# A change to a kernel

A Trainium2 kernel in raw Bass. Each change is traced through the code before it is run; then its result is given, and at the end why.

## The inputs

From the reference program:

~~~python
D_MODEL = 1024
BATCH = 1
SEQ = 256
DEPTH = 4
N_MIXERS = 3
FOX_HEADS = 16
FOX_HEAD_DIM = D_MODEL // FOX_HEADS
Q_BLOCK = 128
S5_GROUP = 16
S5_GROUPS = D_MODEL // S5_GROUP
S5_STATE = 64
SCAN_CHUNK = 128
POOL_WINDOWS = (2, 4, 8, 16)
POOL_GROUP = D_MODEL // len(POOL_WINDOWS)
D_FF = ((8 * D_MODEL + 3 * 256 - 1) // (3 * 256)) * 256
DN_ALPHA = (2.0 * DEPTH) ** 0.25
DN_BETA = (8.0 * DEPTH) ** -0.25
LN_EPS = 1e-5
N_FOX = (DEPTH + 2) // 3
N_S5 = (DEPTH + 1) // 3
N_POOL = DEPTH // 3
kernel_name = "fox_s5_pool_interleaved_deepnorm"
_drawn_inputs = setup_inputs
def setup_inputs(seed: int = 0) -> dict:
    key = jax.random.key(seed)
    ks = jax.random.split(key, 32)
    f32 = jnp.float32
    def nrm(k, shape, sc):
        return jax.random.normal(k, shape, f32) * sc
    d = D_MODEL
    a_im_base = math.pi * jnp.arange(S5_STATE, dtype=f32)
    return {
        "x": nrm(ks[0], (BATCH, SEQ, d), 1.0),
        "ln_g": 1.0 + nrm(ks[1], (DEPTH, 2, d), 0.02),
        "ln_b": nrm(ks[2], (DEPTH, 2, d), 0.02),
        "fox_w_qkv": nrm(ks[3], (N_FOX, d, 3 * d), d ** -0.5),
        "fox_w_f": nrm(ks[4], (N_FOX, d, FOX_HEADS), 0.1 * d ** -0.5),
        "fox_b_f": jax.random.uniform(ks[5], (N_FOX, FOX_HEADS), f32, 1.0, 6.0),
        "fox_w_o": nrm(ks[6], (N_FOX, d, d), DN_BETA * d ** -0.5),
        "s5_w_in": nrm(ks[7], (N_S5, d, d), d ** -0.5),
        "s5_a_re": -0.5 + nrm(ks[8], (N_S5, S5_GROUPS, S5_STATE), 0.01),
        "s5_a_im": a_im_base + nrm(ks[9], (N_S5, S5_GROUPS, S5_STATE), 0.01),
        "s5_log_dt": jax.random.uniform(ks[10], (N_S5, S5_GROUPS), f32, math.log(1e-3), math.log(1e-1)),
        "s5_b_re": nrm(ks[11], (N_S5, S5_GROUPS, S5_STATE, S5_GROUP), (2 * S5_GROUP) ** -0.5),
        "s5_b_im": nrm(ks[12], (N_S5, S5_GROUPS, S5_STATE, S5_GROUP), (2 * S5_GROUP) ** -0.5),
        "s5_c_re": nrm(ks[13], (N_S5, S5_GROUPS, S5_GROUP, S5_STATE), S5_STATE ** -0.5),
        "s5_c_im": nrm(ks[14], (N_S5, S5_GROUPS, S5_GROUP, S5_STATE), S5_STATE ** -0.5),
        "s5_d": nrm(ks[15], (N_S5, d), 1.0),
        "s5_w_glu": nrm(ks[16], (N_S5, d, 2 * d), DN_BETA * d ** -0.5),
        "s5_b_glu": nrm(ks[17], (N_S5, 2 * d), 0.02),
        "pool_w_in": nrm(ks[18], (N_POOL, d, d), d ** -0.5),
        "pool_w_grp": nrm(ks[19], (N_POOL, len(POOL_WINDOWS), POOL_GROUP, POOL_GROUP), POOL_GROUP ** -0.5),
        "pool_scale": 1.0 + nrm(ks[20], (N_POOL, d), 0.02),
        "pool_w_out": nrm(ks[21], (N_POOL, d, d), DN_BETA * d ** -0.5),
        "ffn_w1": nrm(ks[22], (DEPTH, d, D_FF), d ** -0.5),
        "ffn_w3": nrm(ks[23], (DEPTH, d, D_FF), d ** -0.5),
        "ffn_w2": nrm(ks[24], (DEPTH, D_FF, d), DN_BETA * D_FF ** -0.5),
    }
def setup_inputs(seed=0):
    import zlib
    import numpy as np
    out = dict(_drawn_inputs(seed))
    spreads = {}
    factors = {'fox_w_f': 37.087,
     's5_a_re': 64.0,
     's5_a_im': 64.0,
     's5_log_dt': 64.0,
     's5_b_re': 64.0,
     's5_b_im': 64.0,
     's5_c_re': 64.0,
     's5_c_im': 64.0,
     's5_b_glu': 28.294,
     'pool_scale': 76.324}
    for name, (base, spread) in spreads.items():
        noise = np.random.default_rng([zlib.crc32(name.encode()), seed]).standard_normal(out[name].shape)
        drawn = base * np.exp(spread * noise) if base else spread * noise
        out[name] = __import__('jax').numpy.asarray(drawn.astype(out[name].dtype))
    for name, factor in factors.items():
        out[name] = (out[name] * factor).astype(out[name].dtype)
    return out
~~~

## The kernel

This version passes the check below. Parts that the changes do not touch are left out, as marked.

~~~python
from contextlib import ExitStack
import numpy as np
import concourse.bass as bass
from concourse import mybir
F32 = mybir.dt.float32
F32R = mybir.dt.float32r
I32 = mybir.dt.int32
ALU = mybir.AluOpType
ACT = mybir.ActivationFunctionType
AX_X = mybir.AxisListType.X
P = 128
SEQ = 256
D = 1024
KC = D // P
TM = SEQ // P
HALF = 512
DEPTH = 4
D_FF = 2816
FCH = D_FF // P
HEADS, HD = 16, 64
# ... lines 21 to 25 left out
ALPHA = (2.0 * DEPTH) ** 0.25
LN_EPS = 1e-5
NEG = -1.0e30
RAW = 4
SPL = 4
# ... lines 31 to 36 stand in the diff
T_FFN = 3 * FCH
MIXERS = ("fox", "s5", "pool", "fox")
MIX_TILES = {"fox": T_FOX, "s5": T_S5, "pool": T_POOL}
# ... lines 40 to 47 left out
C_N = C_ID16 + GC
WIN_EDGE = SEQ
WIN_N = WIN_EDGE + P
# ... lines 51 to 55 left out
def constants():
# ... lines 57 to 67 left out
    for w, win in enumerate(WINDOWS):
        at = C_N + w * WIN_N
# ... lines 70 to 76 left out
def build(nc, t, layers=DEPTH, last_ffn=True):
    starts = []
    at = 0
    for l in range(layers):
        starts.append(at)
        at += MIX_TILES[MIXERS[l]] + T_FFN
    n_tiles = at
    n_ln = 2 * layers
    F0, S0 = starts[0] + T_FOX, starts[1]
# ... lines 86 to 91 stand in the diff
        place, before, held = [], [], {}
        for c in range(n_tiles):
            if c == QA_OUT:
                order = order[:2] + more[2:] + order[2:]
            if c == CT_LEFT:
                order = [p for p in order if p in first]
            if c == G0:
                order = first
            if c == CT_IN:
# ... lines 101 to 106 stand in the diff
            place.append(p)
            before.append(held.get(p))
            held[p] = c
        for c in (QA_OUT + 2, QA_OUT + 3, CT_IN, CT_IN + 1, CT_IN + 2, CT_IN + 3):
            before[c] = None
        return place, before
    place, before = ring()
    with ExitStack() as ctx:
        def sb(name, shape, dt=F32):
            return ctx.enter_context(nc.sbuf_tensor(name, shape, dt))
        def sem(name):
            return ctx.enter_context(nc.semaphore(name))
        def overlay(*specs):
            with ExitStack() as inner:
                return [inner.enter_context(nc.sbuf_tensor(n, s, d)) for n, s, d in specs]
        bank = [ctx.enter_context(nc.psum_tensor(f"bank{i}", [P, HALF], F32)) for i in range(8)]
# ... lines 123 to 137 left out
        raw = sb("raw", [P, RAW, D])
        whi = sb("whi", [P, SPL, D], F32R)
        wlo = sb("wlo", [P, SPL, D], F32R)
        x_tm = sb("x_tm", [P, TM, D])
# ... lines 142 to 149 left out
        silu = sb("silu", [P, SEQ])
        hval = sb("hval", [P, SEQ])
        with ExitStack() as inner:
            hhi = inner.enter_context(nc.sbuf_tensor("hhi", [P, 2, SEQ], F32R))
            hlo = inner.enter_context(nc.sbuf_tensor("hlo", [P, 2, SEQ], F32R))
        zg, = overlay(("zg", [HEADS, 4, SEQ], F32))
        sc_last, = overlay(("sc_last", [P, 2, 3 * P], F32))
        turn_sb = sb("turn_sb", [P, 2, HALF])
        _, h3hi, h3lo, h4hi, h4lo = overlay(("below_h3", [P, D], F32), ("h3hi", [P, SEQ], F32R), ("h3lo", [P, SEQ], F32R),
                                            ("h4hi", [P, SEQ], F32R), ("h4lo", [P, SEQ], F32R))
# ... lines 160 to 165 stand in the diff
                return h3hi[:, :], h3lo[:, :]
            if c == FCH - 1:
                return h4hi[:, :], h4lo[:, :]
            return hhi[:, c % 2, :], hlo[:, c % 2, :]
        ohi, olo = overlay(("ohi", [P, KC, SEQ], F32R), ("olo", [P, KC, SEQ], F32R))
        cosT, sinT = overlay(("cosT", [P, GROUPS, NBLK], F32), ("sinT", [P, GROUPS, NBLK], F32))
        sb("held", [P, 2 * KC * SEQ])
        ka, vt, sc, pT, ones, wf_hi, wf_lo = overlay(
            ("ka", [KQ, HEADS, SEQ], F32), ("vt", [P, TM, D], F32),
            ("sc", [P, 2, 3 * P], F32), ("pT", [P, 2, 3 * P], F32), ("ones", [HEADS, SEQ], F32),
            ("wf_hi", [P, KC, HEADS], F32R), ("wf_lo", [P, KC, HEADS], F32R))
        BT = sb("BT", [P, GROUPS, P])
        _, qa_first = overlay(("below_qa_first", [P, EXT * D], F32), ("qa_first", [KQ, HEADS, SEQ], F32))
# ... lines 179 to 185 left out
        def ahead_at(l, step):
            return AHEAD if l > 0 else min(step // 3, 2) if step < PAIRS else min(2 + step - PAIRS, AHEAD)
        ext_hi, ext_lo = ext[:, :, 0, :], ext[:, :, 1, :]
# ... lines 189 to 204 stand in the diff
            return toepA[:, g, :] if g < GROUPS // 2 else BT[:, g - GROUPS // 4, :]
        def after_fox(n):
            return n >= 0 and n % 2 == 0 and MIXERS[n // 2] == "fox"
# ... lines 208 to 224 left out
        raw_landed = [sem(f"raw_landed{i}") for i in range(RAW)]
        w_hi, w_lo, w_used = sem("w_hi"), sem("w_lo"), sem("w_used")
        small_landed, cst_landed, prm_landed, id_landed = sem("small_landed"), sem("cst_landed"), sem("prm_landed"), sem("id_landed")
        qa0_rows = sem("qa0_rows")
        wfhi_sb, wflo_sb, gate_c, mag_ready = sem("wfhi_sb"), sem("wflo_sb"), sem("gate_c"), sem("mag_ready")
        later_landed, x_landed, bglu_landed = sem("later_landed"), [sem("x0_landed"), sem("x1_landed")], sem("bglu_landed")
        ones_set, bhi_sb, blo_sb = sem("ones_set"), sem("bhi_sb"), sem("blo_sb")
        acc_read = sem("acc_read")
        sub_done, zeros_set = sem("sub_done"), sem("zeros_set")
        var_ready, std_ready = sem("var_ready"), sem("std_ready")
        xn_ready = [sem("xn0_ready"), sem("xn1_ready")]
        up_ps, hT_ps = sem("up_ps"), sem("hT_ps")
        xnT_ready, xhi_ready, xT_ready = sem("xnT_ready"), sem("xhi_ready"), sem("xT_ready")
        gb_landed = sem("gb_landed")
# ... lines 239 to 244 stand in the diff
        v_sb, q_sb, k_sb = sem("v_sb"), sem("q_sb"), sem("k_sb")
        s_ps, s_sb, e_sb, p_sb = sem("s_ps"), sem("s_sb"), sem("e_sb"), sem("p_sb")
        pT_ps, pT_sb, o_ps, ohi_sb, olo_sb = sem("pT_ps"), sem("pT_sb"), sem("o_ps"), sem("ohi_sb"), sem("olo_sb")
        prm_act, prm_dve = sem("prm_act"), sem("prm_dve")
        lam_ready, zz_ready, bc_scaled, b0_copied, turns = sem("lam_ready"), sem("zz_ready"), sem("bc_scaled"), sem("b0_copied"), sem("turns")
        wb_ps, bt_sb, bt_made, m_ps, m_sb, m_d, m_st, zero_st, tables = (
            sem(n) for n in ("wb_ps", "bt_sb", "bt_made", "m_ps", "m_sb", "m_d", "m_st", "zero_st", "tables"))
        u_ps, ug0_sb, ug1_sb = sem("u_ps"), sem("ug0_sb"), sem("ug1_sb")
        tp_ld = [sem(f"tp_ld{j}") for j in range(4)]
        u0_sb, u1_sb, uT_ps, uT_sb = sem("u0_sb"), sem("u1_sb"), sem("uT_ps"), sem("uT_sb")
        u2_ld = [sem("u2_ld0"), sem("u2_ld1")]
        by_n_ps, by_n_sb, by_n_sw = sem("by_n_ps"), sem("by_n_sb"), sem("by_n_sw")
        st_ps, st_sb, sw_ps, rot_sb, g_sb, gw_ps, hs_sb = (sem(n) for n in ("st_ps", "st_sb", "sw_ps", "rot_sb", "g_sb", "gw_ps", "hs_sb"))
        y_ps, y_sb, yT_ps, yhi_sb, ylo_sb = (sem(n) for n in ("y_ps", "y_sb", "yT_ps", "yhi_sb", "ylo_sb"))
        glu_ps, sig_sb = sem("glu_ps"), sem("sig_sb")
        win_landed, uh_ps, uh_sb = sem("win_landed"), sem("uh_ps"), sem("uh_sb")
        pool_ps, phi_sb, plo_sb = sem("pool_ps"), sem("phi_sb"), sem("plo_sb")
        pg_ps, zhi_sb, zlo_sb = sem("pg_ps"), sem("zhi_sb"), sem("zlo_sb")
# ... lines 263 to 301 left out
        def _(sp):
            sp.dma_start(cst[:, 0:P], t["consts"][:, 0:P]).then_inc(id_landed, 16)
            sp.dma_start(x_tm[:, 0, :], t["x"][0:P, :]).then_inc(x_landed[0], 16)
            for c in range(RAW):
# ... lines 306 to 308 left out
                if c == 1:
                    sp.dma_start(cst[:, P:], t["consts"][:, P:C_N]).then_inc(cst_landed, 16)
                    for dst, src in FIRST:
                        sp.dma_start(dst, src).then_inc(small_landed, 16)
            def toep_load(j):
                dst = toepA[:, 16 * j:16 * j + 16, :] if j < 2 else BT[:, 16 * (j - 1):16 * (j - 1) + 16, :]
                sp.dma_start(dst, t["toep"][:, j * 2 * D:(j + 1) * 2 * D].rearrange("p (g n) -> p g n", g=16)).then_inc(tp_ld[j], 16)
            def u_moves(h):
                sp.wait_ge(u1_sb, h + 1)
                for j in (2 * h, 2 * h + 1):
                    sp.dma_start(U2[32 * j + 16:32 * j + 32, :, :], u_tm[:, 1, 256 * j:256 * j + 256]).then_inc(u2_ld[h], 16)
            def toep_moves(T0):
                sp.wait_ge(m_st, 16 * 64)
                sp.wait_ge(w_used, T0 + KC)
                toep_load(0)
                toep_load(1)
                for j in (2, 3):
                    sp.wait_ge(by_n_ps, j)
                    toep_load(j)
                sp.wait_ge(by_n_ps, 4)
                for r in range(4):
# ... lines 330 to 340 stand in the diff
                    if MIXERS[l] == "pool" and at in range(MIX_TILES["pool"]):
# ... lines 342 to 351 stand in the diff
                    h, k = (c - T1) // 4, T1 + 2 * ((c - T1) % 4)
                    sp.dma_start(raw[:, c % RAW, :].rearrange("p (k d) -> p k d", k=2),
                                 t["w"][k:k + 2, :, h * HALF:(h + 1) * HALF].rearrange("k p d -> p k d")).then_inc(raw_landed[c % RAW], 16)
                else:
                    sp.dma_start(raw[:, c % RAW, :], t["w"][tile_at(c)]).then_inc(raw_landed[c % RAW], 16)
                if c == T1 + 4 + RAW:
                    u_moves(0)
                if c == T1 + KC + RAW - 1:
                    u_moves(1)
                    toep_moves(T1)
            sp.wait_ge(out_ready[1], 1)
            sp.dma_start(t["out"][P:SEQ, 0:HALF], x_tm[:, 1, 0:HALF]).then_inc(stored, 16)
        @block.gpsimd
        def _(pool):
            pool.wait_ge(cst_landed, 16)
            own = [0]
            def step(ins):
                own[0] += 1
                ins.then_inc(pool_own, 1)
                pool.wait_ge(pool_own, own[0])
            TT = nc.gpsimd.tensor_tensor
# ... lines 373 to 380 left out
            def s5_parameters():
# ... lines 382 to 414 left out
                step(TT(mag8[:, :], r(4), r(4), ALU.mult))
                nc.gpsimd.memset(r(31)[:, 0:1], 0.0).then_inc(lam_ready, 1)
            def s5_turns():
                pool.wait_ge(w_used, CT_LEFT)
# ... lines 419 to 421 left out
                step(TS(prm[:, 1, :], prm[:, 1, :], sgn, None, ALU.mult))
                nc.gpsimd.memset(cosT[:, :, 0:1], 1.0)
# ... lines 424 to 430 stand in the diff
                        bc = lambda v: v[:, gs].unsqueeze(2).to_broadcast([P, n_g, k])
                        e1, e2 = (slot[0][:, i * HALF:i * HALF + n_g * k].rearrange("p (g n) -> p g n", g=n_g) for i in range(2))
                        cmul(cosT[:, gs, k:2 * k], sinT[:, gs, k:2 * k], cosT[:, gs, 0:k], sinT[:, gs, 0:k], bc(a[0]), bc(a[1]), e1, e2)
                    if 2 * k < NBLK:
# ... lines 435 to 440 stand in the diff
                if kind == "fox":
                    if l > 0:
# ... lines 443 to 446 left out
                    if l == 0 and layers > 1:
                        s5_parameters()
                        step(nc.gpsimd.memset(slot[2][:, 0:D], 0.0))
                        for k in range(8):
                            pool.dma_start(t["toep"][:, k * D:(k + 1) * D], slot[2][:, 0:D]).then_inc(zero_st, 16)
                        pool.wait_ge(zero_st, 16 * 8)
                for k in range(2):
# ... lines 454 to 457 left out
                    if kind == "s5" and k == 1 and "pool" in MIXERS[:layers]:
# ... lines 459 to 461 left out
                    if n == 1 and layers > 1:
                        s5_turns()
                        for h in range(2):
                            pool.wait_ge(m_d, h + 1)
# ... lines 466 to 471 stand in the diff
            nxt = [0]
            own = [0]
            def step(ins):
                own[0] += 1
                ins.then_inc(act_own, 1)
                act.wait_ge(act_own, own[0])
            def hi(c):
                act.wait_ge(raw_landed[c % RAW], 16 * (c // RAW + 1))
                if before[c] is not None:
                    act.wait_ge(w_used, before[c] + 1)
                if c in (QA_OUT + 2, QA_OUT + 3):
                    act.wait_ge(s_ps, HEADS)
                if c == FAR:
# ... lines 485 to 491 stand in the diff
                    nxt[0] += 1
            def high(n, m, b):
                act.wait_ge(xnT_ready, nth(n, m, b))
                nc.scalar.activation(xhi[:, 2 * b:2 * b + 2, m * P:(m + 1) * P],
                                     xn_at(n, m, b).rearrange("p (k t) -> p k t", k=2), ACT.Copy).then_inc(xhi_ready, 1)
# ... lines 497 to 504 left out
            def m_half(h):
                for i in range(2):
                    act.wait_ge(m_ps, 2 * h + i + 1)
                    nc.scalar.copy(Msb[h][:, 4 * i:4 * i + 4, :], m_bank(h, i)[:, :].rearrange("p (g n) -> p g n", g=4)).then_inc(m_sb, 1)
# ... lines 509 to 530 left out
            def ffn(l, n):
                T0 = starts[l] + MIX_TILES[MIXERS[l]]
                E0 = FCH * l
                L = AHEAD if l > 0 else 0
                top = T0 + T_FFN + (AHEAD - 1 if l > 0 else 1)
                def split_to(c):
                    hi_to(min(c, top))
                def silu_half(m):
                    nc.scalar.activation(silu[:, :].rearrange("p (c f) -> p c f", c=2),
                                         up_half(n, m)[:, :].rearrange("p (c a f) -> p c a f", c=2, a=2)[:, :, 0, :], ACT.Silu).then_inc(silu_ready, 1)
# ... lines 541 to 563 stand in the diff
                act.wait_ge(h_ready, E0 + 1)
                silu_half(1)
                h_half(0)
                split_to(T0 + 6)
                h_half(1)
                if s5_here:
                    act.wait_ge(bc_scaled, 1)
                    nc.scalar.copy(BTs[:, :, STEP - 1, :], BA).then_inc(b0_copied, 1)
                for c in range(2, FCH):
# ... lines 573 to 578 left out
            def fox(l, f):
# ... lines 580 to 582 left out
                nc.scalar.activation(wf_hi[:, :, :], wf[:, f, :, :], ACT.Copy).then_inc(wfhi_sb, 1)
# ... lines 584 to 793 left out
            act.dma_start(t["out"][0:P, :], x_tm[:, 0, :]).then_inc(stored, 16)
            act.wait_ge(out_ready[1], 2)
            act.dma_start(t["out"][P:SEQ, HALF:D], x_tm[:, 1, HALF:D]).then_inc(stored, 16)
            act.wait_ge(stored, 16 * 3)
        @block.vector
        def _(dve):
# ... lines 800 to 802 left out
            def step(ins):
                own[0] += 1
                ins.then_inc(dve_own, 1)
                dve.wait_ge(dve_own, own[0])
            def mark(ins):
                own[0] += 1
                ins.then_inc(dve_own, 1)
            def marked():
# ... lines 811 to 817 stand in the diff
                    nxt[0] += 1
            def residual(n, m, j, src):
                if n > 0:
                    dve.wait_ge(xn_ready[m], 2 * n)
                cols = slice(j * HALF, (j + 1) * HALF)
# ... lines 823 to 828 stand in the diff
                mark(V.bn_stats(stats[:, j, :], x_tm[:, m, j * HALF:(j + 1) * HALF]))
            def low(n, m, b):
                dve.wait_ge(xhi_ready, nth(n, m, b) if n >= 0 else opened(m, b))
                pair, cols = slice(2 * b, 2 * b + 2), slice(m * P, (m + 1) * P)
                V.tensor_tensor(xlo[:, pair, cols], xn_at(n, m, b).rearrange("p (k t) -> p k t", k=2),
                                xhi[:, pair, cols].bitcast(F32), ALU.subtract).then_inc(xT_ready, 1)
            def opening():
                for i, (m, b) in enumerate(opening_order):
                    low(-1, m, b)
                    if i in (1, 5, 7):
                        lo_to((1, 5, 7).index(i))
            def ln(n, last_tile, ahead, glu=None, between=False):
# ... lines 841 to 854 left out
                def centred(m, j):
                    dve.wait_ge(var_ready, 2 * n + m + 1)
                    cols = slice(j * HALF, (j + 1) * HALF)
# ... lines 858 to 861 left out
                def shifted(m, j):
                    marked()
                    cols = slice(j * HALF, (j + 1) * HALF)
# ... lines 865 to 905 left out
            def ffn(l, n):
                T0 = starts[l] + MIX_TILES[MIXERS[l]]
                E0 = FCH * l
                L = AHEAD if l > 0 else 0
                top = T0 + T_FFN + (AHEAD - 1 if l > 0 else 1)
# ... lines 911 to 914 left out
                def split_to(c):
                    lo_to(min(c, top))
# ... lines 917 to 920 left out
                def gate_half(m):
                    dve.wait_ge(silu_ready, E0 + m + 1)
                    V.tensor_tensor(h_tm[m].rearrange("p (c f) -> p c f", c=2), up_half(n, m)[:, :].rearrange("p (c a f) -> p c a f", c=2, a=2)[:, :, 1, :],
                                    silu[:, :].rearrange("p (c f) -> p c f", c=2), ALU.mult).then_inc(h_ready, 1)
                def h_low(m):
                    dve.wait_ge(hhi_ready, E0 + m + 1)
                    cols = slice(m * P, (m + 1) * P)
# ... lines 928 to 941 stand in the diff
                    gate(c)
                    split_to(u + 4 + L)
                    if c < FCH - 1:
                        table_piece()
                    gate_lo(c)
# ... lines 947 to 956 stand in the diff
                h_low(0)
                scale(5)
                split_to(T0 + 6)
                h_low(1)
                scale(6)
                for c in range(2, FCH):
                    chunk(c)
# ... lines 964 to 966 left out
            def fox(l, f):
# ... lines 968 to 972 left out
                V.tensor_tensor(wf_lo[:, :, :], wf[:, f, :, :], wf_hi[:, :, :].bitcast(F32), ALU.subtract).then_inc(wflo_sb, 1)
# ... lines 974 to 1099 left out
            def s5_scale(part):
# ... lines 1101 to 1103 left out
                TT = V.tensor_tensor
# ... lines 1105 to 1129 left out
            def s5_tables(i):
# ... lines 1131 to 1138 left out
                TT = V.tensor_tensor
# ... lines 1140 to 1306 left out
        def _(pe):
            mm = nc.tensor.matmul
# ... lines 1309 to 1342 left out
            def tm_half(c, m, a_hi, a_lo, banks, first, last=False, lo_ready=None):
                cols = slice(m * P, (m + 1) * P)
# ... lines 1345 to 1353 left out
            def tm(c, a_hi, a_lo, banks, first, last, done=None):
                for m in range(TM):
                    ins = tm_half(c, m, a_hi, a_lo, banks, first, last)
                    if done is not None:
                        done(m, ins)
                return ins
# ... lines 1360 to 1378 left out
            def tm_end(n, acts, ready, banks=bank[0:4], swap=0, late=False):
                def product(i, b, lo_act, lo_w, stop=False):
                    c, a_hi, a_lo = acts[i]
                    cols, half = slice(b // 2 * P, (b // 2 + 1) * P), slice((b + swap) % 2 * HALF, ((b + swap) % 2 + 1) * HALF)
# ... lines 1383 to 1409 left out
            def used(ins):
                ins.then_inc(w_used, 1)
# ... lines 1412 to 1432 left out
            def four_tiles(T0, n, m):
# ... lines 1434 to 1442 left out
                def low(b):
# ... lines 1444 to 1461 left out
            def four_more(T0, m, out):
                w = (whi, wlo) if place[T0] == 0 else (ext_hi, ext_lo)
                out = out[:, :].rearrange("p (i f) -> p i f", i=4)
                cols = slice(m * P, (m + 1) * P)
                def product(kc, x, w, start=False, stop=False):
                    return mm(out, x[:, kc, cols], w[:, 0:4, kc * P:(kc + 1) * P], start=start, stop=stop)
                pe.wait_ge(w_hi, T0 + 4)
# ... lines 1469 to 1471 left out
                pe.wait_ge(w_lo, T0 + 4)
# ... lines 1473 to 1475 left out
            def ffn(l, n):
                T0 = starts[l] + MIX_TILES[MIXERS[l]]
                E0 = FCH * l
                acc = bank[0:4]
                def h_turned(m):
                    pe.wait_ge(h_ready, E0 + m + 1)
                    for c in range(2):
# ... lines 1483 to 1503 stand in the diff
                    for i in range(2):
                        if b >= 1:
# ... lines 1506 to 1509 left out
                s5_here = l == 0 and layers > 1
                pe.wait_ge(w_lo, T0 + 4)
                four_tiles(T0, n, 0).then_inc(up_ps, 1)
                four_tiles(T0, n, 1).then_inc(w_used, 4)
                h_turned(0)
# ... lines 1515 to 1526 stand in the diff
                    if s5_here and c == FCH - 2:
                        m_half(0)
                down(FCH - 4)
# ... lines 1530 to 1536 stand in the diff
                E1, E2 = PAIRS * f, HEADS * f
                def gate_logits():
                    pe.wait_ge(xT_ready, 8 * (n + 1) + 8 if n >= 0 else 8)
                    pe.wait_ge(wflo_sb, f + 1)
                    for kc in range(KC):
                        mm(bank[4][0:HEADS, 0:SEQ], wf_hi[:, kc, :], xhi[:, kc, :], start=(kc == 0), stop=False)
                        mm(bank[4][0:HEADS, 0:SEQ], wf_hi[:, kc, :], xlo[:, kc, :], start=False, stop=False)
                        ins = mm(bank[4][0:HEADS, 0:SEQ], wf_lo[:, kc, :], xhi[:, kc, :], start=False, stop=(kc == KC - 1))
                    ins.then_inc(gate_ps, 1)
                if n < 0:
                    used(tm_first(T0, bank[0:4]))
                    for c in range(1, KC):
                        pe.wait_ge(w_lo, T0 + c + 1)
# ... lines 1550 to 1571 left out
                acc = acc_banks("fox")
# ... lines 1573 to 1602 left out
                def outputs(p):
# ... lines 1604 to 1606 left out
                    for s in range(2):
                        h = 2 * p + s
                        pe.wait_ge(pT_sb, E2 + h + 1)
                        dst = slice(s * HD, (s + 1) * HD)
# ... lines 1611 to 1649 left out
            def s5(l, n):
                T0 = starts[l]
                def u_half(i, m, ready=False):
                    h, t = i // 4, T0 + i
                    dst, cols = bank[2 * h + m][:, :], slice(m * P, (m + 1) * P)
# ... lines 1655 to 1688 left out
                def states(j):
# ... lines 1690 to 1694 left out
                    for q in range(4):
                        at = j // 2 * HALF + q * P
# ... lines 1697 to 1814 left out
            def poolmix(l, n):
                T0 = starts[l]
                def pooled(p):
                    q, at = p // 2, (3 - p) * WIN_N
                    pe.wait_ge(uh_sb, 2 * q + 2)
                    for e in range(2):
                        cols = slice((2 * (p % 2) + e) * P, (2 * (p % 2) + e + 1) * P)
# ... lines 1822 to 1884 left out
def _pack(w):
# ... lines 1886 to 1888 left out
    def tm(a, kc):
        tiles.append(a[kc * P:(kc + 1) * P, :])
# ... lines 1891 to 1966 left out
~~~

## The check

Each version is built for the chip and then run in the instruction-level simulator with its race detector on. The run must end, and the outputs must be finite and agree with the reference within bounds. A version can fail by a data race, a semaphore race, a deadlock, NaN or inf, wrong values, a read of memory that it has not written, or a refusal by the build. The simulator fills memory that was never written with NaN and refuses most reads of bytes that still belong to an earlier tile.

## Change 1, to the kernel above

~~~diff
--- before.py
+++ after.py
@@ -31,6 +31,7 @@
 EXT = 4
 AHEAD = 4
 LAST = 3
+SEVEN = 8
 T_FOX = KC + 2 * PAIRS + KC
 T_S5 = KC + 2 * KC
 T_POOL = KC + 2 + KC
@@ -86,6 +87,18 @@
     G0, F1 = S0 + KC, S0 + T_S5
     QA_OUT, CT_LEFT, FAR, CT_IN = F0 - 4, F0 + 6, S0 + 1, F1 - 8
     SKIPS = (starts[2] - 40, starts[2] + 12, starts[3] + 12)
+    def up_at(l, c):
+        if l > 0 and c < FCH - 3:
+            return 2 * c if c < 2 else 6 * (c // 2) - 2 + 2 * (c % 2)
+        return 2 * c if c < 3 else 3 * c - 1 if c < FCH - 2 else 2 * c + FCH - 4
+    def down_at(l, c):
+        if l > 0 and c < 2 * SEVEN:
+            return 6 * (c // 2) + 8 + c % 2
+        if l > 0 and c < FCH - 4:
+            return 6 * SEVEN + 6 + c - 2 * SEVEN
+        return 6 + c if c < 2 else 3 * c + 4 if c < FCH - 4 else T_FFN - FCH + c
+    seven_of = {starts[l] + MIX_TILES[MIXERS[l]] + down_at(l, c): ((l - 1) * SEVEN + c // 2, c % 2)
+                for l in range(1, layers) for c in range(2 * SEVEN)}
     def ring():
         first, more = list(range(SPL)), list(range(SPL, SPL + EXT))
         order = first + more[:2]
@@ -101,6 +114,11 @@
                 order = more + order
             if c in SKIPS:
                 order = order[2:] + order[:2]
+            if c in seven_of:
+                pair, second = seven_of[c]
+                place.append(None)
+                before.append(c - 9 if pair % SEVEN == 0 else c - 5 - second)
+                continue
             p = SPL + EXT if c == FAR else order[0]
             if c != FAR:
                 order = order[1:] + [p]
@@ -160,6 +178,9 @@
         KQ = HD + HEADS
         _, qa_late = overlay(("below_qa_late", [P, 3 * 2 * D], F32), ("qa_late", [KQ, HEADS, SEQ], F32))
         _, far_hi, far_lo = overlay(("below_far", [P, 4 * 2 * D], F32), ("far_hi", [P, D], F32R), ("far_lo", [P, D], F32R))
+        _, hs_hi, hs_lo, hs, mix, sums, shi, slo = overlay(
+            ("below_seven", [P, 3 * 2 * D], F32), ("hs_hi", [P, 2, 8, P], F32R), ("hs_lo", [P, 2, 8, P], F32R), ("hs", [P, 8, P], F32),
+            ("mix", [P, 3, HALF], F32), ("sums", [P, 4, HALF], F32), ("shi", [P, 7, HALF], F32R), ("slo", [P, 7, HALF], F32R))
         slot = [sb(f"slot{i}", [P, 2 * D]) for i in range(5)]
         def h_buf(c):
             if c == FCH - 2:
@@ -189,16 +210,23 @@
         def qa_of(f):
             return (qa_first, qa_late)[f]
         h_tm = [slot[0][:, m * SEQ:(m + 1) * SEQ] for m in range(TM)]
+        def in_seven(c, w):
+            first = seven_of[c][1]
+            return w[:, first:2 * first + 1, :].rearrange("p a d -> p (a d)")
+        def width(c):
+            return HALF if c in seven_of and seven_of[c][1] == 0 else D
         def hi_of(c):
+            if c in seven_of:
+                return in_seven(c, shi)
             p = place[c]
             return whi[:, p, :] if p < SPL else ext_hi[:, p - SPL, :] if p < SPL + EXT else far_hi[:, :]
         def lo_of(c):
+            if c in seven_of:
+                return in_seven(c, slo)
             p = place[c]
             return wlo[:, p, :] if p < SPL else ext_lo[:, p - SPL, :] if p < SPL + EXT else far_lo[:, :]
-        def up_at(c):
-            return 2 * c if c < 3 else 3 * c - 1 if c < FCH - 2 else 2 * c + FCH - 4
-        def down_at(c):
-            return 6 + c if c < 2 else 3 * c + 4 if c < FCH - 4 else T_FFN - FCH + c
+        def h_count(l, c):
+            return c + 1 if l == 0 else FCH + (l - 1) * (FCH - 2 * SEVEN) + c - 2 * SEVEN + 1
         def acc_banks(kind):
             return [bank[4], bank[5], bank[2], bank[3]] if kind == "fox" else bank[0:4]
         def toep_of(g):
@@ -239,6 +267,9 @@
         silu_ready = sem("silu_ready")
         h_ready, hhi_ready, hlo_ready = sem("h_ready"), sem("hhi_ready"), sem("hlo_ready")
         dve_own, act_own, pool_own = sem("dve_own"), sem("act_own"), sem("pool_own")
+        sums_made, sum_hi, sum_lo = sem("sums_made"), sem("sum_hi"), sem("sum_lo")
+        hs_set, hs_hi_set, hs_lo_set = sem("hs_set"), sem("hs_hi_set"), sem("hs_lo_set")
+        m1_out, m2_read, m_read = sem("m1_out"), sem("m2_read"), sem("m_read")
         stored = sem("stored")
         out_ready = [sem("out0_ready"), sem("out1_ready")]
         gate_ps, gate_z, gate_l, ka_rows, qa_rows = sem("gate_ps"), sem("gate_z"), sem("gate_l"), sem("ka_rows"), sem("qa_rows")
@@ -330,11 +361,12 @@
                     at = r // 2 * D + r % 2 * HALF
                     sp.dma_start(bglu[32 * r:32 * r + 1, :], t["b_glu"][:, at:at + HALF]).then_inc(bglu_landed, 16)
             T1 = starts[1] if layers > 1 else n_tiles
-            ffn_order = [0] * T_FFN
-            for c in range(FCH):
-                ffn_order[up_at(c)] = max(3 * c - 1, 0)
-                ffn_order[up_at(c) + 1] = max(3 * c - 1, 0) + 1
-                ffn_order[down_at(c)] = min(3 * c + 4, T_FFN - 1)
+            ffn_order = [[0] * T_FFN for l in range(layers)]
+            for l in range(layers):
+                for c in range(FCH):
+                    ffn_order[l][up_at(l, c)] = max(3 * c - 1, 0)
+                    ffn_order[l][up_at(l, c) + 1] = max(3 * c - 1, 0) + 1
+                    ffn_order[l][down_at(l, c)] = min(3 * c + 4, T_FFN - 1)
             def tile_at(c):
                 for l in range(layers):
                     at = c - starts[l]
@@ -342,10 +374,12 @@
                         return starts[l] + (pool_order + [KC + 1, KC + 2 + 6, KC + 2 + 7, KC] + [KC + 2 + k for k in pool_order[2:]])[at]
                     at = c - starts[l] - MIX_TILES[MIXERS[l]]
                     if at in range(T_FFN):
-                        return c - at + ffn_order[at]
+                        return c - at + ffn_order[l][at]
                 return c
             for c in range(RAW, n_tiles):
                 sp.wait_ge(w_lo, c - RAW + 1)
+                if c - RAW in seven_of:
+                    sp.wait_ge(sums_made, 2 * seven_of[c - RAW][0] + 2)
                 for dst, src in LATER.get(c - KC - RAW, []):
                     sp.dma_start(dst, src).then_inc(later_landed, 16)
                 if T1 <= c < T1 + KC:
@@ -424,7 +458,7 @@
                 step(nc.gpsimd.memset(sinT[:, :, 0:1], 0.0))
                 for k in (1, 2, 4, 8, 16):
                     if 2 * k == NBLK:
-                        pool.wait_ge(w_used, F0 + up_at(FCH - 4))
+                        pool.wait_ge(w_used, F0 + up_at(0, FCH - 4))
                     n_g = min(GROUPS, HALF // k)
                     for g0 in range(0, GROUPS, n_g):
                         gs = slice(g0, g0 + n_g)
@@ -435,6 +469,19 @@
                         cmul(sq[0], sq[1], a[0], a[1], a[0], a[1], r(0), r(1))
                         a, sq = sq, a
                 nc.gpsimd.memset(slot[0][:, 0:1], 0.0).then_inc(turns, 1)
+            def weight_sums(l, p):
+                a = starts[l] + MIX_TILES[MIXERS[l]] + down_at(l, 2 * p)
+                i = (l - 1) * SEVEN + p
+                for c in (a, a + 1):
+                    pool.wait_ge(raw_landed[c % RAW], 16 * (c // RAW + 1))
+                b11, b12 = (raw[:, a % RAW, j * HALF:(j + 1) * HALF] for j in range(2))
+                b21, b22 = (raw[:, (a + 1) % RAW, j * HALF:(j + 1) * HALF] for j in range(2))
+                if i > 0:
+                    pool.wait_ge(sum_lo, 2 * i)
+                step(TT(sums[:, 0, :], b12, b11, ALU.subtract))
+                TT(sums[:, 1, :], b22, b12, ALU.subtract).then_inc(sums_made, 1)
+                step(TT(sums[:, 2, :], b22, sums[:, 0, :], ALU.subtract))
+                TT(sums[:, 3, :], sums[:, 2, :], b21, ALU.subtract).then_inc(sums_made, 1)
             n = 0
             for l in range(layers):
                 kind = MIXERS[l]
@@ -466,6 +513,9 @@
                             for s in range(STEP):
                                 for j in range(4):
                                     pool.dma_start(*toep_block(s, j, h)).then_inc(m_st, 16)
+                    if k == 1 and l > 0:
+                        for p in range(SEVEN):
+                            weight_sums(l, p)
                     n += 1
         @block.scalar
         def _(act):
@@ -485,7 +535,7 @@
                     act.wait_ge(tables, 1)
                 if CT_IN <= c < CT_IN + EXT:
                     act.wait_ge(y_ps, 4)
-                nc.scalar.activation(hi_of(c), raw[:, c % RAW, :], ACT.Copy).then_inc(w_hi, 1)
+                nc.scalar.activation(hi_of(c), raw[:, c % RAW, 0:width(c)], ACT.Copy).then_inc(w_hi, 1)
             def hi_to(c):
                 while nxt[0] <= min(c, n_tiles - 1):
                     hi(nxt[0])
@@ -541,23 +591,71 @@
                 def h_half(m):
                     act.wait_ge(hT_ps, TM * l + m + 1)
                     nc.scalar.activation(hhi[:, :, m * P:(m + 1) * P], bank[6 + m][:, 0:SEQ].rearrange("p (c t) -> p c t", c=2), ACT.Copy).then_inc(hhi_ready, 1)
-                def chunk(c):
-                    u = T0 + up_at(c)
-                    split_to(u + 3 + L)
-                    act.wait_ge(w_used, u + 1)
+                def silu_of(c):
+                    act.wait_ge(h_ready, E0 + c)
+                    act.wait_ge(w_used, T0 + up_at(l, c) + 1)
                     nc.scalar.activation(silu[:, :], bank[4][:, 0:SEQ], ACT.Silu).then_inc(silu_ready, 1)
-                    split_to(u + 4 + L)
-                    if c == 2:
-                        act.wait_ge(w_used, T0 + down_at(0) + 1)
+                def h_high(c):
+                    if l == 0 and c == 2:
+                        act.wait_ge(w_used, T0 + down_at(l, 0) + 1)
+                    if l > 0 and c == FCH - 4:
+                        act.wait_ge(w_used, T0 + down_at(l, c - 2) + 1)
                     act.wait_ge(h_ready, E0 + c + 1)
                     nc.scalar.activation(h_buf(c)[0], hval[:, :], ACT.Copy).then_inc(hhi_ready, 1)
+                def chunk(c):
+                    u = T0 + up_at(l, c)
+                    split_to(u + 3 + L)
+                    silu_of(c)
+                    split_to(u + 4 + L)
+                    h_high(c)
                     split_to(u + 5 + L)
+                def pair_high(p):
+                    i = (l - 1) * SEVEN + p
+                    act.wait_ge(hs_set, i + 1)
+                    nc.scalar.activation(hs_hi[:, p % 2, :, :].rearrange("p a t -> p (a t)"), hs[:, :, :].rearrange("p a t -> p (a t)"),
+                                         ACT.Copy).then_inc(hs_hi_set, 1)
+                def sums_high(p, h):
+                    act.wait_ge(sums_made, 2 * ((l - 1) * SEVEN + p) + h + 1)
+                    nc.scalar.activation(shi[:, 3 + 2 * h:5 + 2 * h, :].rearrange("p a d -> p (a d)"),
+                                         sums[:, 2 * h:2 * h + 2, :].rearrange("p a d -> p (a d)"), ACT.Copy).then_inc(sum_hi, 1)
+                def with_sevens():
+                    silu_half(0)
+                    split_to(T0 + 5)
+                    act.wait_ge(w_used, T0 + 4)
+                    act.wait_ge(h_ready, E0 + 1)
+                    silu_half(1)
+                    split_to(T0 + 7)
+                    pair_high(0)
+                    for p in range(SEVEN):
+                        at = T0 + up_at(l, 2 * p + 2)
+                        split_to(at + 5)
+                        sums_high(p, 0)
+                        silu_of(2 * p + 2)
+                        sums_high(p, 1)
+                        split_to(at + 7)
+                        if p == SEVEN - 1:
+                            h_high(2 * p + 2)
+                        silu_of(2 * p + 3)
+                        split_to(at + 8)
+                        if p == SEVEN - 1:
+                            h_high(2 * p + 3)
+                        else:
+                            pair_high(p + 1)
+                        split_to(at + 9)
+                    act.wait_ge(w_used, T0 + down_at(l, 2 * SEVEN - 1) + 1)
+                    nc.scalar.copy(mix[:, 0, :], bank[1][:, :]).then_inc(m1_out, 1)
+                    for c in range(2 * SEVEN + 2, FCH):
+                        chunk(c)
+                    split_to(top)
                 def bt_block(b):
                     for i in range(2):
                         act.wait_ge(wb_ps, 2 * b + i + 1)
                         nc.scalar.copy(BT[:, 8 * b + 4 * i:8 * b + 4 * i + 4, :], bank[6 + i][:, :].rearrange("p (g n) -> p g n", g=4)).then_inc(bt_sb, 1)
                 s5_here = l == 0 and layers > 1
                 act.wait_ge(up_ps, l + 1)
+                if l > 0:
+                    with_sevens()
+                    return
                 silu_half(0)
                 split_to(T0 + 5)
                 act.wait_ge(w_used, T0 + 4)
@@ -811,7 +909,7 @@
                 dve.wait_ge(dve_own, own[0])
             def lo(c):
                 dve.wait_ge(w_hi, c + 1)
-                V.tensor_tensor(lo_of(c), raw[:, c % RAW, :], hi_of(c).bitcast(F32), ALU.subtract).then_inc(w_lo, 1)
+                V.tensor_tensor(lo_of(c), raw[:, c % RAW, 0:width(c)], hi_of(c).bitcast(F32), ALU.subtract).then_inc(w_lo, 1)
             def lo_to(c):
                 while nxt[0] <= min(c, n_tiles - 1):
                     lo(nxt[0])
@@ -823,6 +921,9 @@
                 if n == 1 and m == 1 and layers > 1:
                     V.scalar_tensor_tensor(x_tm[:, m, cols], x_tm[:, m, cols], ALPHA, src, ALU.mult, ALU.add).then_inc(acc_read, 1)
                     dve.wait_ge(acc_read, j + 1)
+                    return
+                if n % 2 == 1 and n > 1:
+                    step(V.tensor_tensor(x_tm[:, m, cols], src, x_tm[:, m, cols], ALU.add))
                     return
                 step(V.scalar_tensor_tensor(x_tm[:, m, cols], x_tm[:, m, cols], ALPHA, src, ALU.mult, ALU.add))
             def measure(m, j):
@@ -928,14 +1029,104 @@
                     V.tensor_tensor(hlo[:, :, cols], bank[6 + m][:, 0:SEQ].rearrange("p (c t) -> p c t", c=2),
                                     hhi[:, :, cols].bitcast(F32), ALU.subtract).then_inc(hlo_ready, 1)
                 def gate(c):
+                    if l > 0 and c < 2 * SEVEN and c % 2 == 0:
+                        dve.wait_ge(hs_lo_set, (l - 1) * SEVEN + c // 2)
+                    if l > 0 and c > 2 * SEVEN:
+                        dve.wait_ge(hlo_ready, h_count(l, c - 1))
+                    dst = hs[:, 2 * (c % 2):2 * (c % 2) + 2, :].rearrange("p a t -> p (a t)") if l > 0 and c < 2 * SEVEN else hval[:, :]
                     dve.wait_ge(silu_ready, E0 + c + 1)
-                    dve.wait_ge(w_used, T0 + up_at(c) + 2)
-                    V.tensor_tensor(hval[:, :], bank[5][:, 0:SEQ], silu[:, :], ALU.mult).then_inc(h_ready, 1)
+                    dve.wait_ge(w_used, T0 + up_at(l, c) + 2)
+                    V.tensor_tensor(dst, bank[5][:, 0:SEQ], silu[:, :], ALU.mult).then_inc(h_ready, 1)
                 def gate_lo(c):
-                    dve.wait_ge(hhi_ready, E0 + c + 1)
+                    dve.wait_ge(hhi_ready, h_count(l, c))
                     V.tensor_tensor(h_buf(c)[1], hval[:, :], h_buf(c)[0].bitcast(F32), ALU.subtract).then_inc(hlo_ready, 1)
+                def h_block(m):
+                    dve.wait_ge(hT_ps, TM * l + m + 1)
+                    mark(V.tensor_copy(hs[:, m:m + 3:2, :], bank[6 + m][:, 0:SEQ].rearrange("p (c t) -> p c t", c=2)))
+                def pair_sums(p):
+                    if p == 0:
+                        marked()
+                    else:
+                        dve.wait_ge(h_ready, E0 + 2 * p + 2)
+                    mark(V.tensor_tensor(hs[:, 4, :], hs[:, 1, :], hs[:, 3, :], ALU.add))
+                    mark(V.tensor_tensor(hs[:, 5, :], hs[:, 0, :], hs[:, 1, :], ALU.subtract))
+                    marked()
+                    step(V.tensor_tensor(hs[:, 6, :], hs[:, 4, :], hs[:, 0, :], ALU.subtract))
+                    V.tensor_tensor(hs[:, 7, :], hs[:, 2, :], hs[:, 6, :], ALU.subtract).then_inc(hs_set, 1)
+                def pair_low(p):
+                    dve.wait_ge(hs_hi_set, (l - 1) * SEVEN + p + 1)
+                    V.tensor_tensor(hs_lo[:, p % 2, :, :].rearrange("p a t -> p (a t)"), hs[:, :, :].rearrange("p a t -> p (a t)"),
+                                    hs_hi[:, p % 2, :, :].rearrange("p a t -> p (a t)").bitcast(F32), ALU.subtract).then_inc(hs_lo_set, 1)
+                def sums_low(p, h):
+                    dve.wait_ge(sum_hi, 2 * ((l - 1) * SEVEN + p) + h + 1)
+                    V.tensor_tensor(slo[:, 3 + 2 * h:5 + 2 * h, :].rearrange("p a d -> p (a d)"), sums[:, 2 * h:2 * h + 2, :].rearrange("p a d -> p (a d)"),
+                                    shi[:, 3 + 2 * h:5 + 2 * h, :].rearrange("p a d -> p (a d)").bitcast(F32), ALU.subtract).then_inc(sum_lo, 1)
+                def x_at(m, j):
+                    return x_tm[:, m, j * HALF:(j + 1) * HALF]
+                def second_product(p):
+                    dve.wait_ge(w_used, T0 + down_at(l, 2 * p + 1) + 1)
+                    if p == 0:
+                        V.scalar_tensor_tensor(x_at(0, 0), x_at(0, 0), ALPHA, bank[5][:, :], ALU.mult, ALU.add).then_inc(m2_read, 1)
+                    else:
+                        dve.wait_ge(m2_read, (l - 1) * SEVEN + p)
+                        V.tensor_tensor(x_at(0, 0), bank[5][:, :], x_at(0, 0), ALU.add).then_inc(m2_read, 1)
+                def first_sums():
+                    dve.wait_ge(w_used, T0 + down_at(l, 2 * SEVEN - 1) + 1)
+                    dve.wait_ge(m2_read, l * SEVEN)
+                    mark(V.scalar_tensor_tensor(x_at(0, 1), x_at(0, 1), ALPHA, bank[0][:, :], ALU.mult, ALU.add))
+                    dve.wait_ge(m1_out, l)
+                    mark(V.tensor_tensor(mix[:, 1, :], bank[2][:, :], mix[:, 0, :], ALU.add))
+                    mark(V.tensor_tensor(x_at(0, 0), bank[1][:, :], x_at(0, 0), ALU.add))
+                    marked()
+                    V.tensor_tensor(mix[:, 2, :], bank[3][:, :], mix[:, 1, :], ALU.add).then_inc(m_read, 1)
+                def other_sums():
+                    dve.wait_ge(m_read, l)
+                    mark(V.tensor_tensor(x_at(0, 1), x_at(0, 1), mix[:, 1, :], ALU.add))
+                    for j in range(2):
+                        mark(V.scalar_tensor_tensor(x_at(1, j), x_at(1, j), ALPHA, mix[:, 2, :], ALU.mult, ALU.add))
+                    marked()
+                    mark(V.tensor_tensor(x_at(0, 1), bank[7][:, :], x_at(0, 1), ALU.add))
+                    mark(V.tensor_tensor(x_at(1, 0), x_at(1, 0), bank[6][:, :], ALU.subtract))
+                    mark(V.tensor_tensor(x_at(1, 1), bank[7][:, :], x_at(1, 1), ALU.add))
+                    marked()
+                def with_sevens():
+                    gate_half(0)
+                    split_to(T0 + 5)
+                    gate_half(1)
+                    h_block(0)
+                    split_to(T0 + 6)
+                    h_block(1)
+                    pair_sums(0)
+                    split_to(T0 + 7)
+                    pair_low(0)
+                    for p in range(SEVEN):
+                        at = T0 + up_at(l, 2 * p + 2)
+                        if p > 0:
+                            second_product(p - 1)
+                        split_to(at + 5)
+                        sums_low(p, 0)
+                        sums_low(p, 1)
+                        gate(2 * p + 2)
+                        split_to(at + 7)
+                        if p == SEVEN - 1:
+                            gate_lo(2 * p + 2)
+                        split_to(at + 8)
+                        gate(2 * p + 3)
+                        if p < SEVEN - 1:
+                            pair_sums(p + 1)
+                            pair_low(p + 1)
+                        else:
+                            gate_lo(2 * p + 3)
+                        split_to(at + 9)
+                    second_product(SEVEN - 1)
+                    first_sums()
+                    for c in range(2 * SEVEN + 2, FCH):
+                        chunk(c)
+                        if c == 2 * SEVEN + 2:
+                            other_sums()
+                    split_to(top)
                 def chunk(c):
-                    u = T0 + up_at(c)
+                    u = T0 + up_at(l, c)
                     split_to(u + 3 + L)
                     if c < FCH - 1:
                         table_piece()
@@ -947,10 +1138,13 @@
                     split_to(u + 5 + L)
                     if c < FCH - 1:
                         table_piece()
-                    dve.wait_ge(hlo_ready, E0 + c + 1)
+                    dve.wait_ge(hlo_ready, h_count(l, c))
                 def scale(part):
                     if tables_here:
                         s5_scale(part)
+                if l > 0:
+                    with_sevens()
+                    return
                 gate_half(0)
                 split_to(T0 + 5)
                 gate_half(1)
@@ -1483,21 +1677,36 @@
                         ins = nc.tensor.transpose(bank[6 + m][:, c * P:(c + 1) * P], h_tm[m][:, c * P:(c + 1) * P], ident)
                     ins.then_inc(hT_ps, 1)
                 def up1(c):
-                    u = T0 + up_at(c)
+                    u = T0 + up_at(l, c)
                     pe.wait_ge(w_lo, u + 1)
                     if c > 2:
                         pe.wait_ge(silu_ready, E0 + c)
                     used(fm(u, bank[4][:, 0:SEQ], xhi, xlo))
                 def up3(c):
-                    u = T0 + up_at(c) + 1
+                    u = T0 + up_at(l, c) + 1
                     pe.wait_ge(w_lo, u + 1)
                     pe.wait_ge(h_ready, E0 + c)
+                    if l > 0 and c % 2 == 0 and 4 <= c <= 2 * SEVEN + 2:
+                        pe.wait_ge(m2_read, (l - 1) * SEVEN + c // 2 - 1)
                     used(fm(u, bank[5][:, 0:SEQ], xhi, xlo))
                 def down(c):
-                    t = T0 + down_at(c)
+                    t = T0 + down_at(l, c)
                     pe.wait_ge(w_lo, t + 1)
-                    pe.wait_ge(hlo_ready, E0 + (2 if c < 2 else c + 1))
-                    used(tm(t, hhi[:, c % 2, :], hlo[:, c % 2, :], acc, c == 0, False))
+                    pe.wait_ge(hlo_ready, 2 if l == 0 and c < 2 else h_count(l, c))
+                    used(tm(t, hhi[:, c % 2, :], hlo[:, c % 2, :], acc, c == (2 * SEVEN if l > 0 else 0), False))
+                def seven(p):
+                    t, i = T0 + down_at(l, 2 * p), (l - 1) * SEVEN + p
+                    pe.wait_ge(w_lo, t + 2)
+                    pe.wait_ge(hs_lo_set, i + 1)
+                    pe.wait_ge(sum_lo, 2 * i + 2)
+                    for a, w, b in ((0, 0, 1), (7, 2, 0), (3, 6, 6), (4, 3, 7), (6, 5, 2), (5, 4, 3), (2, 1, 5)):
+                        if b == 5:
+                            pe.wait_ge(h_ready, E0 + 2 * p + 4)
+                        mm(bank[b][:, :], hs_hi[:, p % 2, a, :], shi[:, w, :], start=p == 0 or b == 5, stop=False)
+                        low = mm(bank[b][:, :], hs_hi[:, p % 2, a, :], slo[:, w, :], start=False, stop=False)
+                        last = mm(bank[b][:, :], hs_lo[:, p % 2, a, :], shi[:, w, :], start=False, stop=p == SEVEN - 1 or b == 5)
+                    used(low)
+                    used(last)
                 def bt_block(b):
                     pe.wait_ge(bt_made, b + 1)
                     pe.wait_ge(b0_copied, 1)
@@ -1515,12 +1724,19 @@
                 up1(2)
                 h_turned(1)
                 up3(2)
-                down(0)
-                down(1)
+                if l == 0:
+                    down(0)
+                    down(1)
                 for c in range(3, FCH):
                     up1(c)
                     up3(c)
-                    if c < FCH - 3:
+                    if l > 0 and c % 2 == 1 and c <= 2 * SEVEN + 1:
+                        seven(c // 2 - 1)
+                    if l > 0 and c == 2 * SEVEN + 2:
+                        pe.wait_ge(m_read, l)
+                        down(c - 2)
+                        down(c - 1)
+                    if l == 0 and c < FCH - 3:
                         down(c - 1)
                     if s5_here and 5 <= c < 13:
                         bt_block(c - 5)
@@ -1530,7 +1746,7 @@
                 t, h = T0 + T_FFN - 3, FCH - 3
                 def ready(i):
                     pe.wait_ge(w_lo, t + i + 1)
-                    pe.wait_ge(hlo_ready, E0 + h + i + 1)
+                    pe.wait_ge(hlo_ready, h_count(l, h + i))
                 tm_end(n + 1, [(t + i,) + h_buf(h + i) for i in range(3)], ready)
             def fox(l, f, n):
                 T0 = starts[l]
~~~

### Trace

1. Hunks in order.
- `SEVEN = 8`.
- `up_at`/`down_at` take `l`; `seven_of` maps the w2 tiles of chunks 0..15, layers 1..3, to (pair, second).
- `ring()`: seven tiles get `place` None and `before` c-9 or c-5-second.
- New overlay over the slots: `hs_hi`, `hs_lo`, `hs`, `mix`, `sums`, `shi`, `slo`.
- `in_seven`, `width`, `h_count`; nine semaphores.
- SP: per-layer `ffn_order`, wait on `sums_made`.
- Pool: `weight_sums`.
- ACT, DVE: `with_sevens`; `residual` drops ALPHA for n = 3, 5, 7.
- PE: `seven(p)` on banks 0, 1, 2, 3, 5, 6, 7; new `down` order.

2. Tile order for l > 0, relative to T0.
- `up_at`: c=0:0, 1:2, 2:4, 3:6, 4:10, 5:12, 6:16, 7:18, ... 16:46, 17:48, 18:52; c=19 takes the last line, 3·19-1 = 56; 20: 58; 21: 60.
- `down_at`: pair p at 6p+8, 6p+9, so 8, 9 ... 50, 51; c=16:54, 17:55; c=18..21: 62..65.
- All 66 positions are used once. PE consumes 4-7, seven(0) 8-9, 10-13, seven(1), ..., 50-51, 52-53, 54-55, 56-61, 62, then 63-65, so `w_used` still counts in tile order.

3. Overlay space. The overlay is 24576 + 3·8192 + 6144 + 8192 + 2·14336 = 24576 + 24576... corrected: `hs_hi` and `hs_lo` are 2·8·128·4 = 8192 B each, `hs` 4096 B, `mix` 6144 B, `sums` 8192 B, `shi` and `slo` 14336 B each. The total is 24576 + 63488 = 88064 B. The slots take 40960 B, then `ohi`/`olo` overlay `held` (16384 B), then `ka`. So the new tensors cover slot3, slot4 (24576..40960), `held` (40960..57344) and the region of `ka`, `vt` and `BT`. `shi` starts at 59392. `h_tm` in slot0 is untouched. The total cannot be formed, but the overlay ends inside memory the base already allocates after it.

4. Is `shi` written while the mixer still uses those bytes? The first seven tile, T0+8, has `before` = c-9 = T0-1, so `hi` waits `w_used >= T0`: the last mixer tile is consumed. The second, T0+9, also has pair % 8 == 0 and gets c-9 = T0, wait `w_used >= T0+1`. Both are past the mixer's matmuls. Later pairs: first tile c-5 = second tile of the previous pair, second c-6 the same tile; that count comes with `used(last)`, and matmuls complete in program order. This closes.

5. `sums` at 51200..59392 overlays `olo` and 2048 B beyond. Pool writes it after `raw_landed` of T0+8 and T0+9 only, for i = 0, plus its own earlier steps. It runs at k == 1, after the left-out lines 454-457. SP loads T0+9 after `w_lo >= T0+6`, and ACT splits T0+5 up to AHEAD tiles early. In `with_sevens`, `split_to(T0+5)` follows `act.wait_ge(up_ps, l+1)`, unless the mixer code splits ahead; `top` suggests only AHEAD tiles past a phase. With T0+5 split after `up_ps`, the mixer output matmuls are done. The mixer's split lines are left out.

6. Raw slot reuse. SP reloads slot c%4 after `w_lo >= c-3` and, for seven tiles, `sums_made >= 2·pair+2`. Does that cover all four Pool reads? The second increment is on `sums[:, 3]`; `sums[:, 1]` carries the first and the stepped ones are waited. Both increments are needed to reach 2i+2. Deadlock test: the load of a+4 needs the sums of the pair, which need raw a, a+1 and `sum_lo >= 2i`. ACT order at p: `split_to(at+5)` with at = 6p+4, giving 6p+9, then `sums_high`; later `at+9` = 6p+13 needs the load gated on `sums_made`, already met. No cycle.

7. `sums_high(p, 0)` overwrites `shi[3:5]`, read by seven(p-1). It follows `hi(6p+8)`, which waited for `used(last)` of seven(p-1). `slo` follows through `sum_hi`. Closed. PE at that point: seven(p-1) needs `h_ready >= E0+2p+2`, gate(2p+1), done in the previous DVE trip.

8. ACT `split_to(at+7)` = 6p+11, `at+8`, `at+9` are ring tiles; their `before` holders skip the seven tiles and lie four or more ring tiles back. Even with only four slots, 6p+10 would wait on 6p+4 (up1(2p+2)), 6p+11 on 6p+5 (up3). up3(2p+2) needs `h_ready >= E0+2p+2` and `m2_read`, given at the head of the DVE trip. 6p+12 would wait on 6p+6, up1(2p+3), which needs `silu_ready` from `silu_of(2p+2)`, issued earlier. 6p+13 would wait on up3(2p+3), needing gate(2p+2). All are met. SKIPS rotate only; alignment for `four_tiles` matters: `place[T0]` 0 or SPL, and four contiguous slots. Sixteen tiles per layer leave the ring, a multiple of 4 and 8; for a ring of 6 it would not be, but `order = first` from G0 and `more + order` at CT_IN give 4 then 8. The SKIPS indices only rotate by two, and the count is unchanged.

9. `hs` and `silu`. `silu_of(c)` waits `h_ready >= E0+c`, so the previous gate has read `silu`. `gate(c)` for even c waits `hs_lo_set >= c//2`, so pair c/2-1 has been read. `h_block(0)` writes `hs` in the next layer, after waits on `dve_own` that cover the last `pair_low`, which itself waited for `hs_hi_set`. `pair_high(p+1)` writes `hs_hi[(p+1)%2]`, read by seven(p-1), already waited in step 7. `pair_sums` waits `h_ready` for its own engine's write.

10. Banks. seven(0) writes banks 6, 7 after `hs_lo_set`, which follows `h_block`. Banks 0 and 1 from `up_half` in layers 1 and 2: gate_half reads precede it too. Bank 5 waits `h_ready >= E0+2p+4`, the gate(2p+3) read; up3(2p+4) waits `m2_read >= p+1`. For c=18, 8: met by `second_product(7)`. In `first_sums`, DVE reads bank 1 only after `m1_out`. `down(16)` waits `m_read`, on the last DVE read; the earlier marks are waited by `marked()`. Banks 6, 7 are read in `other_sums`; the next PE writes come after `tm_end`, which needs later `hlo_ready`.

11. `h_count`: layer 0 gives 22; later layers give `hhi_ready` for c=16..21, six each: `h_count(1,16)` = 23. Consistent. `h_high(16)` then `silu_of(17)`; gate(17) waits `hlo_ready` of 16. `h_high(18)` waits `w_used >= T0+55`, down(16), issued after up3(18) and `m_read`. `hhi[:, 1]` for c=19 versus down(17): `h_buf(19)` writes after gate(19), which waits up3(19), later than down(17).

12. Algebra. A11=hs0, A21=hs1, A12=hs2, A22=hs3. S1=A21+A22, S3=A11-A21, S2=S1-A11, S4=A12-S2. T1=B12-B11, T3=B22-B12, T2=B22-T1, T4=T2-B21. `shi` 0=B11, 1=B21, 2=B22, 3=T1, 4=T3, 5=T2, 6=T4. Bank1=A11B11, bank0=S4·B22, bank6=A22·T4, bank7=S1T1, bank2=S2T2, bank3=S3T3, bank5=A12B21. U2=M1+M6, U3=U2+M7; C11=bank1+bank5, C12=U2+bank7+bank0, C21=U3-bank6, C22=U3+bank7: Winograd's form holds. ALPHA is applied once per quarter.

13. `second_product(0)` has no `xn_ready` wait, where `residual` has `dve.wait_ge(xn_ready[m], 2 * n)`. If Pool applies the gain and bias to `x_tm` and raises `xn_ready`, is there a chain? `weight_sums` runs after the k == 1 block rather than k == 0, which suggests the FFN norm's Pool work precedes it in code; the placement depends on unseen lines. If that block is the norm before the FFN's end, Pool finishes it, then `sums_made` → `sum_lo` → seven → `second_product` orders the access. If it waited on the FFN output, the result would be a deadlock; `s5_turns` at n == 1 runs during the FFN, which points to the first reading.

14. No printed line gives a fault. The riskiest accesses are `sums` over `olo` and `second_product(0)` on `x_tm`, closed by the `up_ps` and `sums_made` chains. The forecast is a pass, with a race from unseen lines as the main risk.

Verdict before the run: it passes the check (chance of passing: 62 in 100).

### Result

The version passed the check. It also gave the right result on a Trainium2 chip.

## Why change 1 passed

A near version failed with a data race:

~~~text
PsumBankConflict: PSUM bank conflict (core 0): DVE READ(bank1) and the earlier Activation READ(bank1) both use PSUM bank 1, partitions 0-31, and nothing orders them: the earlier instruction is Activation instruction #448 and engine DVE is only synchronized with Activation instructions through #447.
Prior Instruction I-2527 : ACT TensorCopy wait:S[w_used]>=174 out=[dt.float32@mix_set:[[1536, 128], [1, 512]]] in=[dt.float32@bank1_set:[[512, 128], [1, 512]]]  update:S[m1_out]++1
[cut]
~~~

From that version to this one:

~~~diff
--- before.py
+++ after.py
@@ -1074,8 +1074,8 @@
                     dve.wait_ge(w_used, T0 + down_at(l, 2 * SEVEN - 1) + 1)
                     dve.wait_ge(m2_read, l * SEVEN)
-                    mark(V.tensor_tensor(x_at(0, 0), bank[1][:, :], x_at(0, 0), ALU.add))
+                    mark(V.scalar_tensor_tensor(x_at(0, 1), x_at(0, 1), ALPHA, bank[0][:, :], ALU.mult, ALU.add))
                     dve.wait_ge(m1_out, l)
                     mark(V.tensor_tensor(mix[:, 1, :], bank[2][:, :], mix[:, 0, :], ALU.add))
-                    mark(V.scalar_tensor_tensor(x_at(0, 1), x_at(0, 1), ALPHA, bank[0][:, :], ALU.mult, ALU.add))
+                    mark(V.tensor_tensor(x_at(0, 0), bank[1][:, :], x_at(0, 0), ALU.add))
                     marked()
                     V.tensor_tensor(mix[:, 2, :], bank[3][:, :], mix[:, 1, :], ALU.add).then_inc(m_read, 1)
~~~

The tightest place is bank 1 after `seven(SEVEN - 1)`. Two engines read it: ACT with `nc.scalar.copy(mix[:, 0, :], bank[1][:, :]).then_inc(m1_out, 1)` and DVE with `V.tensor_tensor(x_at(0, 0), bank[1][:, :], x_at(0, 0), ALU.add)`. Both are released by the same count, `w_used >= T0 + down_at(l, 2 * SEVEN - 1) + 1`, which alone does not order them. In this version the DVE read stands after `dve.wait_ge(m1_out, l)`, and `m1_out` is raised by the copy itself. In `first_sums`, the one DVE access ahead of that wait reads bank 0.

The near version swapped those two DVE lines, so the bank 1 read came before the wait. The message shows that pair: DVE READ(bank1) against I-2527, the ACT copy into `mix` that waits on `w_used` and updates `m1_out`. DVE was synchronized with ACT only through #447, and the copy is #448. The DVE instruction is cut from the message; the `x_at(0, 0)` add is the only read of bank 1 that the diff moves.

The rule: two engines may not touch one PSUM bank × quadrant unordered, even when both only read. The message enforces it, and the Trainium skill, PSUM — Partial Sum Buffer, reports it measured on trn2: error 1004 and mostly wrong data for colliding readers. The near version on a chip: not run.

The trace in hindsight. Step 10 decided it: "DVE reads bank 1 only after `m1_out`".

Step 3 drops its first sum, which counts `hs` as 8192 B, and its corrected figures hold: the sizes sum to 63488 B, and `hs_hi`, `hs_lo`, `hs`, `mix`, `sums` take 34816 B, so `shi` starts at 24576 + 34816 = 59392. 

Steps 5 and 13 rested on left-out lines: the mixer's split-ahead and Pool's `xn_ready` block. Step 8 guessed at ring alignment under `SKIPS`. The pass with the race detector on settles the doubts over `sums` above `olo` and over `second_product(0)` on `x_tm` for the check; the chip run gave right values.

To carry over. When a change makes ScalarE and VectorE both read one PSUM accumulator after the same matmul count, check that the second read stands after a wait on the first engine's completion, since two reads of one bank × quadrant also collide. A shared wait on the producer does not order the two readers.
